# A change to a kernel

A Trainium2 kernel in raw Bass for eight cores. Each change is traced through the code before it is run; then its result is given, and at the end why.

## The inputs

From the reference program:

~~~python
D_MODEL = 1024
BATCH = 16
SEQ = 2048
DEPTH = 1
DEC_BATCH = 128
DEC_SEQ = 8
PAST_LEN = 16384
PAGE_SIZE = 128
N_HEADS = 8
QK_NOPE = 64
QK_ROPE = 32
QK_HEAD = QK_NOPE + QK_ROPE
V_HEAD = 64
Q_LORA = 384
KV_LORA = 256
ROPE_THETA = 10000.0
ATTN_SCALE = QK_HEAD ** -0.5
Q_BLOCK = 128
CONV_DIM = 512
CONV_WIDTH = 3
D_FF = int(math.ceil(8 * D_MODEL / 3 / 256)) * 256
ALPHA = (2.0 * DEPTH) ** 0.25
BETA = (8.0 * DEPTH) ** -0.25
LN_EPS = 1e-5
RMS_EPS = 1e-6
SPLITS = [Q_LORA, Q_LORA + KV_LORA, Q_LORA + KV_LORA + QK_ROPE, Q_LORA + KV_LORA + QK_ROPE + 3 * CONV_DIM]
N_IN = SPLITS[-1] + 2 * D_MODEL
def setup_inputs(seed: int = 0) -> dict:
    key = jax.random.key(seed)
    ks = jax.random.split(key, 32)
    n_pages = PAST_LEN // PAGE_SIZE
    n_pool = -(-5 * DEC_BATCH * n_pages // 4)
    L = DEPTH
    def nrm(k, shape, scale):
        return jax.random.normal(k, shape, jnp.float32) * scale
    page_table = jax.random.permutation(ks[5], n_pool)[:DEC_BATCH * n_pages].reshape(DEC_BATCH, n_pages).astype(jnp.int32)
    return {
        'x_prompt': nrm(ks[0], (BATCH, SEQ, D_MODEL), 1.0),
        'x_sample': nrm(ks[1], (DEC_BATCH, DEC_SEQ, D_MODEL), 1.0),
        'cache_kv_latent': nrm(ks[2], (L, n_pool, PAGE_SIZE, KV_LORA), 1.0),
        'cache_k_rope': nrm(ks[3], (L, n_pool, PAGE_SIZE, QK_ROPE), 1.0),
        'state_conv': nrm(ks[4], (L, DEC_BATCH, CONV_WIDTH - 1, CONV_DIM), 1.0),
        'page_table': page_table,
        'c_prompt': nrm(ks[6], (BATCH, D_MODEL), 1.0),
        'c_sample': nrm(ks[7], (DEC_BATCH, D_MODEL), 1.0),
        'w_ada': nrm(ks[8], (L, D_MODEL, 6 * D_MODEL), 0.5 * D_MODEL ** -0.5),
        'b_ada': nrm(ks[9], (L, 6 * D_MODEL), 0.01),
        'w_in': nrm(ks[10], (L, D_MODEL, N_IN), D_MODEL ** -0.5),
        'q_norm_g': 1.0 + nrm(ks[11], (L, Q_LORA), 0.01),
        'kv_norm_g': 1.0 + nrm(ks[12], (L, KV_LORA), 0.01),
        'w_uq': nrm(ks[13], (L, Q_LORA, N_HEADS * QK_HEAD), Q_LORA ** -0.5),
        'w_ukv': nrm(ks[14], (L, KV_LORA, N_HEADS, QK_NOPE + V_HEAD), KV_LORA ** -0.5),
        'w_oa': nrm(ks[15], (L, N_HEADS * V_HEAD, D_MODEL), BETA * (N_HEADS * V_HEAD) ** -0.5),
        'conv_w': nrm(ks[16], (L, CONV_WIDTH, CONV_DIM), CONV_WIDTH ** -0.5),
        'w_oc': nrm(ks[17], (L, CONV_DIM, D_MODEL), BETA * CONV_DIM ** -0.5),
        'w_o': nrm(ks[18], (L, D_MODEL, D_MODEL), BETA * D_MODEL ** -0.5),
        'ln1_g': 1.0 + nrm(ks[19], (L, D_MODEL), 0.01),
        'ln1_b': nrm(ks[20], (L, D_MODEL), 0.01),
        'w_ff1': nrm(ks[21], (L, D_MODEL, D_FF), D_MODEL ** -0.5),
        'w_ff3': nrm(ks[22], (L, D_MODEL, D_FF), D_MODEL ** -0.5),
        'w_ff2': nrm(ks[23], (L, D_FF, D_MODEL), BETA * D_FF ** -0.5),
        'ln2_g': 1.0 + nrm(ks[24], (L, D_MODEL), 0.01),
        'ln2_b': nrm(ks[25], (L, D_MODEL), 0.01),
    }
~~~

## The kernel

This version passes the check below. Parts that the changes do not touch are left out, as marked.

~~~python
import numpy as np
import ml_dtypes
from contextlib import ExitStack
import concourse.bass as bass
import concourse.mybir as mybir
from concourse.bass_utils import run_bass_kernel_spmd
F32 = mybir.dt.float32
BF16 = mybir.dt.bfloat16
I32 = mybir.dt.int32
AF = mybir.ActivationFunctionType
ALU = mybir.AluOpType
AX = mybir.AxisListType
D = 1024
# ... lines 14 to 18 left out
DFF = 2816
NIN = 4256
DEPTH = 1
ALPHA = (2.0 * DEPTH) ** 0.25
# ... lines 23 to 25 left out
PB, SB, T = 2, 16, 8
# ... lines 27 to 35 left out
TS = 4
SW = 128 * TS
NFC = DFF // 128
# ... lines 39 to 45 stand in the diff
    NST = SEQ // SW
    NS = PB * NST
    NTS = SEQ // 128
# ... lines 49 to 56 left out
    def dtmp(name, shape, dt):
        return nc.dram_tensor(name, list(shape), dt, kind="Internal").ap()
    xp = din("xp", [PB * SEQ, D]); xs = din("xs", [128, D])
# ... lines 60 to 63 left out
    wd = {n: din(n, [a, b]) for n, a, b in WNAMES}
    bada_d = din("b_ada", [1, 6 * D]); badaf_d = din("b_adaf", [128, 16])
    qg_d = din("q_norm_g", [1, QL]); kvg_d = din("kv_norm_g", [1, KVL]); convw_d = din("conv_w", [128, 4, 3])
    lnd = [din(n, [1, D]) for n in ("ln1_g", "ln1_b", "ln2_g", "ln2_b")]
    ropep_d = din("ropep", [128, NTS, 2, QKR]); ropes_d = din("ropes", [128, 2, QKR])
    ident_d = din("ident", [128, 128], BF16); maskc_d = din("maskc", [128, 128], BF16); maskt_d = din("maskt", [128, 128], BF16)
    mnew_d = din("mnew", [128, 240], BF16); ones_d = din("ones", [2, NH * SEQ], BF16)
    yp = dout("yp", [PB * SEQ, D]); ys = dout("ys", [128, D])
    latp = dout("latp", [PB * SEQ, KVL]); krp = dout("krp", [PB * SEQ, QKR]); convp = dout("convp", [PB, 128, 4, 2])
# ... lines 73 to 80 stand in the diff
        off = mark["at"]
        n = 1
        for s in shape[1:]:
            n *= s
        mark["at"] = off + (n * (2 if dt == BF16 else 4) + 31) // 32 * 32
        assert mark["at"] <= nc.sbuf_usable_end, (name, mark["at"])
        return nc.alloc_sbuf_tensor_at("sb_" + name, list(shape), dt, offset=off)
    def sem(name):
        return es.enter_context(nc.semaphore(name))
    ident = sb("ident", [128, 128], BF16); epsr = sb("epsr", [128, 1]); epsl = sb("epsl", [128, 1])
    bst = sb("bst", [128, 2, 6]); mv = sb("mv", [128, TS, 2]); lsd = sb("lsd", [128, TS]); lrs = sb("lrs", [128, TS]); nmr = sb("nmr", [128, TS])
    bst2 = sb("bst2", [128, 2, 6]); mv2 = sb("mv2", [128, TS, 2]); lsd2 = sb("lsd2", [128, TS]); lrs2 = sb("lrs2", [128, TS]); nmr2 = sb("nmr2", [128, TS])
# ... lines 93 to 108 left out
    c_end = mark["at"]
# ... lines 110 to 123 left out
    kv_begin = mark["at"]
    w_kv = sb("w_kv", [128, 2, NH * 128], BF16)
    w1_begin = mark["at"]
    mark["at"] = p_begin
    oTs = sb("oTs", [128, 4, 128], BF16)
# ... lines 129 to 168 left out
    PTb = [sb(f"PTb{i}", [128, 2 * SW], BF16) for i in range(3)]; O = sb("O", [128, TS, NH * VH], BF16); oT = sb("oT", [128, 4, SW], BF16)
    att_end = mark["at"]
# ... lines 171 to 203 stand in the diff
    bank_out = [sem(f"bank_out{i}") for i in range(8)]
    ps_full = sem("ps_full")
# ... lines 206 to 210 left out
    def bank(*k):
        b = bank_of[k]
        return pair[b // 2][:, (b % 2) * 512:(b % 2) * 512 + 512] if b < 6 else one[b - 6][:, :]
    def bank_bf(*k):
        return bank(*k).bitcast(BF16)
    def dbl(*k):
        return pair[bank_of[k] // 2][:, :]
    def dbl_bf(*k):
        return pair[bank_of[k] // 2][:, :].bitcast(BF16)
    def full(*k):
        return ps_full, filled_at[k]
    def freed(*k):
        return bank_out[bank_of[k]], freed_at[k]
# ... lines 224 to 226 left out
    hs_rdy, h_rdy, hT_st = sem("hs_rdy"), sem("h_rdy"), sem("hT_st")
    sq_rdy, sd_rdy, rinv_rdy, nb_rdy, ckv_rdy, lat_st = (sem(n) for n in ("sq_rdy", "sd_rdy", "rinv_rdy", "nb_rdy", "ckv_rdy", "lat_st"))
    krt_rdy, krb_rdy, kr_st = sem("krt_rdy"), sem("krb_rdy"), sem("kr_st")
    qnope_rdy, qr_rdy = sem("qnope_rdy"), sem("qr_rdy")
    cg_rdy, cb_st, cvo_st, us_ld, us_rdy, cvo_rdy = (sem(n) for n in ("cg_rdy", "cb_st", "cvo_st", "us_ld", "us_rdy", "cvo_rdy"))
    k_st, v_st, q_st, q_ld = sem("k_st"), sem("v_st"), sem("q_st"), [sem("q_ld0"), sem("q_ld1")]; k_ld = [sem(f"k_ld{i}") for i in range(NH)]; v_ld = [sem(f"v_ld{i}") for i in range(NH)]
    kv_ones, qrz_zero, qrz_act, qrz_dve, eps_rdy = sem("kv_ones"), sem("qrz_zero"), sem("qrz_act"), sem("qrz_dve"), sem("eps_rdy")
    nm_rdy, pv_done, o_rdy, oT_st = sem("nm_rdy"), sem("pv_done"), sem("o_rdy"), sem("oT_st")
# ... lines 235 to 247 stand in the diff
        return TS if p else 1
    def tile0(p):
# ... lines 250 to 252 left out
    def tiles_a(a):
        return TS if a < NS else 1
# ... lines 255 to 268 left out
    order = [b * NST + q for b in range(PB) for q in range(NST, 0, -1)]
# ... lines 270 to 297 left out
        for _ in steps:
# ... lines 299 to 303 left out
    def group_a(a):
        return a // NST if a < NS else PB
# ... lines 306 to 312 stand in the diff
    def parts_at(k):
        i = place[heads[blks[k][0]][0]]
        if i == 0:
            return []
        a, k0, k1 = MERGES[i - 1], step0[i] + 4, step0[i + 1]
# ... lines 318 to 327 stand in the diff
            if k[0] in SMALL:
                b = small[small_at[0] % len(small)]
# ... lines 330 to 354 left out
        def mm(o, lhs, rhs, KC):
            for kc in range(KC):
                m = h.matmul(o, lhs(kc), rhs(kc), start=kc == 0, stop=kc == KC - 1)
            return m
# ... lines 359 to 616 left out
        def merge(a, mc, part):
# ... lines 618 to 627 left out
            if mc == 0:
                if a == NS:
                    h.wait_ge(oT_ld, 16)
                else:
                    h.wait_ge(*freed("oT", a + 1))
# ... lines 633 to 635 left out
        def h2_transposes(n):
            h.wait_ge(h2_rdy, n + 1)
# ... lines 638 to 668 stand in the diff
            for t in range(tiles_a(a)):
                o = open2("f2", a, t)
                for c in range(2):
# ... lines 672 to 679 stand in the diff
        o = open1("af")
        for mc in range(16):
# ... lines 682 to 684 left out
        for kc in range(2):
# ... lines 686 to 690 left out
        for _ in proj(0):
# ... lines 692 to 721 left out
        for mc in range(8):
            for part in range(3):
# ... lines 724 to 735 stand in the diff
    def act_program(h):
        past, n_up = [], {}
        def up(ins, s):
            ins.then_inc(s, 1)
            n_up[s] = n_up.get(s, 0) + 1
            past.append((s, n_up[s]))
        def out(ins, *k):
            ins.then_inc(freed(*k)[0], 1)
            past.append(freed(*k))
        def after(n=2):
            if len(past) >= n:
                h.wait_ge(*past[-n])
# ... lines 748 to 873 left out
        def merge(a, mc, part):
            if part == 2:
                return
            n = 128 * tiles_a(a)
            h.wait_ge(*full("g", a, mc, part))
            if m_no(a, mc) > 1:
                h.wait_ge(m_rdy, m_no(a, mc) - 1)
            after()
            out(h.activation(out=TG[:, part, 0:n], in_=bank("g", a, mc, part)[:, 0:n], func=AF.Tanh, scale=0.5), "g", a, mc, part)
        def sample_weights(i):
# ... lines 884 to 890 left out
            src = dbl("s", i) if k else bank("s", i)
# ... lines 892 to 904 left out
        up(h.activation(out=cTs[:], in_=cTf[:], func=AF.Silu), c_silu)
        for _ in proj(0):
# ... lines 907 to 912 left out
        for kc in range(8):
# ... lines 914 to 924 left out
        def deviation(n):
            h.wait_ge(mv_rdy, n + 1)
            after()
            t = n % TS
            up(h.activation(out=lsd[:, t:t + 1], in_=mv[:, t, 1:2], func=AF.Sqrt, bias=epsl[:, 0:1], scale=1.0), lsd_rdy)
        def normalise(n):
# ... lines 931 to 958 stand in the diff
                if c == 1 and a:
                    h.wait_ge(mv2_rdy, a)
                    after()
                    up(h.activation(out=lsd2[:, 0:nt], in_=mv2[:, 0:nt, 1], func=AF.Sqrt, bias=epsl[:, 0:1], scale=1.0), lsd2_rdy)
                if a <= NS:
                    n = 128 * tiles_a(a)
                    h.wait_ge(*full("ff", a, c))
                    if c >= 2:
                        h.wait_ge(*freed("ff", a, c - 2))
                    elif a:
# ... lines 969 to 981 stand in the diff
            ins.then_inc(s, 1)
            n_up[s] = n_up.get(s, 0) + 1
            past.append((s, n_up[s]))
        def out(ins, *k):
            ins.then_inc(freed(*k)[0], 1)
            past.append(freed(*k))
        def after(n=2):
            if len(past) >= n:
                h.wait_ge(*past[-n])
        def mul(o, a, b):
            return h.tensor_tensor(out=o, in0=a, in1=b, op=ALU.mult)
        def add(o, a, b):
            return h.tensor_tensor(out=o, in0=a, in1=b, op=ALU.add)
        def copy(o, a):
            return h.tensor_copy(out=o, in_=a)
# ... lines 997 to 1196 left out
        def merge(a, mc, part):
            if part < 2:
                return
            n = 128 * tiles_a(a)
            c = m_no(a, mc) - 1
            h.wait_ge(*freed("g", a, mc, 0))
            h.wait_ge(*freed("g", a, mc, 1))
            h.wait_ge(*full("yy", a, mc))
            after(1)
            out(h.scalar_tensor_tensor(out=TG[:, :, 0:n], in0=TG[:, :, 0:n], scalar=1.0, in1=dbl("yy", a, mc).rearrange("p (g k) -> p g k", k=512)[:, :, 0:n],
                                       op0=ALU.add, op1=ALU.mult), "yy", a, mc)
            if c >= 2:
                h.wait_ge(mT_st[c % 2], 16 * (c // 2))
            after(1)
            up(add(mTc[c % 2][:, 0:n], TG[:, 0, 0:n], TG[:, 1, 0:n]), m_rdy)
# ... lines 1212 to 1288 left out
        up(h.tensor_scalar_add(out=adaF[:, 8:16, :], in0=adaF[:, 8:16, :], scalar1=1.0), adaf_rdy)
        for kc in range(2):
# ... lines 1291 to 1294 left out
        for kc in range(8):
# ... lines 1296 to 1302 left out
        for _ in proj(0):
# ... lines 1304 to 1308 left out
        for kc in range(2):
# ... lines 1310 to 1312 left out
        for half in range(2):
            h.wait_ge(bada_ld, 32 * (half + 1))
            for v in range(3):
                for c in range(2):
# ... lines 1317 to 1321 left out
                    src = dbl("at", half, v, c)
                    if half == 1 and c == 0:
                        out(h.scalar_tensor_tensor(out=adst[k % 2][:], in0=src, scalar=1.0, in1=badat[c][:], op0=ALU.add, op1=ALU.add), "at", half, v, c)
# ... lines 1325 to 1335 left out
                    sample_max(i + 1)
                sample_values(i)
# ... lines 1338 to 1361 stand in the diff
            after()
# ... lines 1363 to 1382 stand in the diff
                if a <= NS:
                    n = 128 * tiles_a(a)
                    h.wait_ge(silu_rdy, NFC * a + c + 1)
# ... lines 1386 to 1425 stand in the diff
        h.memset(epsl[:], LN_EPS).then_inc(eps_rdy, 1)
        h.wait_ge(eps_rdy, 2)
        h.memset(gkbc[:, KVL:LAT], 1.0).then_inc(eps_rdy, 1)
        for kc in range(8):
            h.dma_start(out=wada[:, kc, :], in_=wd["w_ada"][kc * 128:(kc + 1) * 128, 0:2 * D]).then_inc(wada_ld, 16)
        for kc in range(8):
            h.dma_start(out=w_in1[:, kc, :], in_=wd["w_in"][kc * 128:(kc + 1) * 128, 0:GATE0]).then_inc(w1_ld, 16)
        for kc in range(3):
            h.dma_start(out=w_uq[:, kc, :], in_=wd["w_uq"][kc * 128:(kc + 1) * 128, :]).then_inc(w1_ld, 16)
        for kc in range(2):
# ... lines 1436 to 1439 left out
        for half in range(2):
            h.wait_ge(*(full("at", 0, 2, 1) if half else full("af")))
            for kc in range(8):
                h.dma_start(out=wada[:, kc, :], in_=wd["w_ada"][kc * 128:(kc + 1) * 128, (half + 1) * 2 * D:(half + 2) * 2 * D]).then_inc(wada_ld, 16)
# ... lines 1444 to 1447 left out
        weights = [(w_g, kc, wd["w_in"][kc * 128:(kc + 1) * 128, GATE0:NIN]) for kc in range(8)]
        weights += [(w, kc, wd[n][kc * 128:(kc + 1) * 128, :]) for w, n in ((w_oa, "w_oa"), (w_oc, "w_oc")) for kc in range(4)]
# ... lines 1450 to 1455 stand in the diff
            if n >= n_first and weights:
                if n == n_first:
                    h.wait_ge(*freed("qb", NS, TS - 1))
                    h.wait_ge(*freed("b", NS, 3))
                    h.wait_ge(cb_st, 16 * (NS + 1))
                    h.wait_ge(k_st, 16 * 9 * NS)
                    h.wait_ge(v_st, 16 * NS)
                    h.wait_ge(q_st, 16 * NS)
# ... lines 1464 to 1469 stand in the diff
                    h.wait_ge(*full("pv", unit_of_page((m - NXB) // 2)))
                h.indirect_dma_start(out=Xb[m % NXB][:, :], out_offset=None, in_=pool_d[g][:, :],
# ... lines 1472 to 1477 stand in the diff
        h.wait_ge(o_rdy, NS * NH)
        h.wait_ge(*full("oT", order[-1]))
# ... lines 1480 to 1490 stand in the diff
            if s is pool_step:
                n_step[0] += 1
                h.wait_ge(pool_step, n_step[0])
        h.wait_ge(ln1_ld, 32)
        for n in range(NROW):
            a, t = rows_of(n)
            if t == 0 and (a == 0 or group_a(a) != group_a(a - 1)):
                h.wait_ge(ada_ld, 32 * (group_a(a) + 1))
                step(h.tensor_tensor(out=ptmp[:], in0=G2[:], in1=ln1[:, 1, :], op=ALU.mult))
                step(h.tensor_tensor(out=B2[:], in0=B2[:], in1=ptmp[:], op=ALU.add))
                step(h.tensor_tensor(out=G2[:], in0=G2[:], in1=ln1[:, 0, :], op=ALU.mult))
# ... lines 1502 to 1524 stand in the diff
                     (gkbc[:, 0:KVL], kvg_d.partition_broadcast(128)), (convw[:], convw_d), (ropep[:], ropep_d), (ropes[:], ropes_d), (badaf[:], badaf_d), (ptT[0:NPG, :], pt_d)):
            h.dma_start(out=o, in_=i).then_inc(const_ld, 16)
        def x_load(p):
            for kc in range(8):
# ... lines 1529 to 1531 left out
                if p:
                    src = xpT[kc * 128:(kc + 1) * 128, (p - 1) * SW:p * SW]
                else:
                    src = xsT[kc * 128:(kc + 1) * 128, :]
# ... lines 1536 to 1600 left out
        def merge_store(a, mc):
            n = 128 * tiles_a(a)
            c = m_no(a, mc) - 1
            h.wait_ge(m_rdy, c + 1)
            h.dma_start(out=mT_d[a, :, mc, 0:n], in_=mTc[c % 2][:, 0:n]).then_inc(mT_st[c % 2], 16)
# ... lines 1606 to 1631 left out
        for a, mc, part in parts_at(len(blks) - 1):
            if part == 2:
                merge_done(a, mc)
        def x_rows(t_, a, t):
            return t_[a * SW + t * 128:a * SW + (t + 1) * 128, :]
        def gate_row_load(g):
            h.dma_start(out=g1bc[:], in_=ada_d[g, :, 0:D]).then_inc(g1_ld, 16)
        def rows_load(g):
            for o, c in ((B2, 1), (G2, 2)):
                h.dma_start(out=o[:], in_=ada_d[g, :, c * D:(c + 1) * D]).then_inc(ada_ld, 16)
        def out_load(a):
# ... lines 1643 to 1665 stand in the diff
        gate_row_load(0)
        rows_load(0)
# ... lines 1668 to 1734 stand in the diff
            pe_program(h)
        @block.scalar
        def _(h):
            act_program(h)
        @block.vector
        def _(h):
            dve_program(h)
        @block.gpsimd
        def _(h):
            pool_program(h)
        @block.sync
        def _(h):
# ... lines 1747 to 1755 left out
def run(inputs, SEQ, NPG, NPOOL, PAST):
# ... lines 1757 to 1770 left out
    mc = np.where(np.arange(128)[None, :] <= np.arange(128)[:, None], 0.0, NEG).astype(np.float32)
# ... lines 1772 to 1784 left out
    xp = f(inputs["x_prompt"]); xs = f(inputs["x_sample"]); ptab = f(inputs["page_table"]).astype(np.int32)
# ... lines 1786 to 1797 left out
    R = res.results
# ... lines 1799 to 1807 left out
    SEQ = inputs["x_prompt"].shape[1]
# ... lines 1809 to 1811 left out
~~~

## The check

Each version is built for the chip and then run in the instruction-level simulator with its race detector on. The run must end, and the outputs must be finite and agree with the reference within bounds. A version can fail by a data race, a semaphore race, a deadlock, NaN or inf, wrong values, a read of memory that it has not written, or a refusal by the build. The simulator fills memory that was never written with NaN and refuses most reads of bytes that still belong to an earlier tile. The race detector takes semaphore waits and drains, with what follows from them, as order. Queue order serves between TensorE's matmuls and transposes, except in the row-tile case below; on another engine it does not order a compute instruction's write after an earlier compute instruction's read, whatever the distance. It also counts as data races, when nothing orders them, two engines on one PSUM bank and 32-partition quadrant, reads included; two matmuls from different row tiles of one tiling mode into one bank and quadrant; and two Pool instructions in which different Q7 cores both read or both write the same 16 partitions, the cores being counted from each operand's start partition. A wait on an engine's compute instruction covers its earlier compute instructions. Most reads of SBUF or PSUM bytes last written under another tensor's name are refused, padding included.

## Change 1, to the kernel above

~~~diff
--- before.py
+++ after.py
@@ -39,7 +39,9 @@
 NFG = NFC // 2
 NXB = 6
 NXR = 3
-LAG = 4
+NR = 8
+NH2 = 3
+NWR = 3
 WNAMES = (("w_ada", D, 6 * D), ("w_in", D, NIN), ("w_uq", QL, NH * QKH), ("w_ukv", KVL, NH * 128), ("w_oa", NH * VH, D),
           ("w_oc", CD, D), ("w_o", D, D), ("w_ff1", D, DFF), ("w_ff3", D, DFF), ("w_ff2", DFF, D))
 def build(SEQ, NPG, NPOOL):
@@ -73,8 +75,8 @@
     lats = dout("lats", [128, KVL]); krs = dout("krs", [128, QKR]); convs = dout("convs", [128, 4, SB, 2])
     hT_d = dtmp("hT_d", [NS + 1, 128, 8, SW], BF16); oT_d = dtmp("oT_d", [128, 4, 128], BF16); mT_d = dtmp("mT_d", [NS + 1, 128, 8, SW], BF16)
     qT_d = dtmp("qT_d", [NS, QKH, NH, SW], BF16); K_d = dtmp("K_d", [PB, QKH, NH, SEQ], BF16); V_d = dtmp("V_d", [PB, 128, NH, NTS * (VH + 1)], BF16)
-    cbT_d = dtmp("cbT_d", [NS + 1, 128, 4, SW], BF16); h2T_d = dtmp("h2T_d", [NS + 1, 128, 8, SW], BF16)
-    x1_d = dtmp("x1_d", [PB * SEQ + 128, D], F32); ada_d = dtmp("ada_d", [3, 128, 4 * D], F32)
+    cbT_d = dtmp("cbT_d", [NS + 1, 128, 4, SW], BF16)
+    w13_d = dtmp("w13_d", [NFG, 128, 2, 8, 256], BF16); ada_d = dtmp("ada_d", [3, 128, 4 * D], F32)
     base = (nc.sbuf_base + 191) // 64 * 64
     mark = {"at": base}
     def sb(name, shape, dt=F32):
@@ -171,33 +173,37 @@
     w_g = sb("w_g", [128, 8, 2 * D], BF16); w_oa = sb("w_oa", [128, 4, D], BF16); w_oc = sb("w_oc", [128, 4, D], BF16)
     TG = sb("TG", [128, 2, SW])
     mark["at"] = c_end
-    w_o = sb("w_o", [128, 8, D], BF16); mT = [sb(f"mT{i}", [128, 8, SW], BF16) for i in range(2)]
-    R = [sb(f"R{i}", [128, D]) for i in range(TS)]; tmp = sb("tmp", [128, D]); ptmp = sb("ptmp", [128, D])
-    assert mark["at"] <= kv_begin
+    w_o = sb("w_o", [128, 8, D], BF16)
+    mT = sb("mT", [128, 8, SW], BF16)
+    r_begin = mark["at"]
+    R = [sb(f"R{i}", [128, D]) for i in range(NR)]; ptmp = sb("ptmp", [128, D])
+    assert mark["at"] <= kv_begin - 1024
+    mark["at"] = kv_begin
+    ln2 = [sb("ln2g", [128, D])]
+    assert mark["at"] <= w1_begin
     mark["at"] = w1_begin
+    tmp = sb("tmp", [128, D]); h2 = [sb(f"h2_{i}", [128, D], BF16) for i in range(NH2)]
     g1bc = sb("g1bc", [128, D]); G2 = sb("G2", [128, D]); B2 = sb("B2", [128, D]); ln1 = sb("ln1", [128, 2, D])
-    h2 = [sb(f"h2_{i}", [128, D], BF16) for i in range(2)]; h2T = [sb(f"h2T{i}", [128, 8, 128], BF16) for i in range(2)]
-    row_end = mark["at"]
-    NEARLY, NMID = 5, 10
-    w_f = {}
-    def ff_group(g):
-        for n in ("f1", "f3"):
-            w_f[n, g] = sb(f"w_{n}_{g}", [128, 8, 256], BF16)
+    h2Tb = sb("h2Tb", [128, 8, SW], BF16); w_f = [sb(f"w_f{i}", [128, 2, 8, 256], BF16) for i in range(NWR)]; SIL = [sb(f"SIL{i}", [128, SW]) for i in range(2)]
+    assert mark["at"] <= att_end - 8192
+    ln2 += [sb("ln2b", [128, D])]
+    aT = []
+    def more_aT(end):
+        while len(aT) < NFC and mark["at"] + 2 * SW <= end:
+            aT.append(sb(f"aT{len(aT)}", [128, SW], BF16))
+    more_aT(att_end)
+    mark["at"] = att_end
+    w_f2 = sb("w_f2", [128, NFC, D], BF16); g2bc = sb("g2bc", [128, D])
+    more_aT(nc.sbuf_usable_end)
     mark["at"] = b_begin
-    h2Tb = sb("h2Tb", [128, 8, SW], BF16); SIL = [sb(f"SIL{i}", [128, SW]) for i in range(2)]
-    w_f2 = sb("w_f2", [128, NFC, D], BF16)
-    RB = [sb(f"RB{i}", [128, D]) for i in range(TS)]; tmpB = sb("tmpB", [128, D])
-    ln2 = [sb("ln2g", [128, D]), sb("ln2b", [128, D])]; ln1b = [sb("ln1g", [128, D]), sb("ln1b", [128, D])]; g2bc = sb("g2bc", [128, D])
-    for g in range(NMID, NFG):
-        ff_group(g)
-    assert mark["at"] >= row_end
-    for g in range(NEARLY):
-        ff_group(g)
-    assert mark["at"] <= att_end - 8192
-    ff_group(NEARLY)
-    aT = sb("aT", [128, NFC, SW], BF16)
-    for g in range(NEARLY + 1, NMID):
-        ff_group(g)
+    more_aT(c_end)
+    assert len(aT) == NFC
+    mark["at"] = c_end
+    w_fo = [sb(f"w_fo{i}", [128, 2, 8, 256], BF16) for i in range(2)]
+    w_fm = sb("w_fm", [128, 2, 8, 256], BF16)
+    mark["at"] = r_begin + 4 * D
+    w_fr = sb("w_fr", [128, 2, 8, 256], BF16)
+    w_slot = w_f + w_fo + [w_fm, w_fr]
     pair = [es.enter_context(nc.psum_tensor(f"ps_pair{i}", [128, 1024], F32)) for i in range(3)]
     one = [es.enter_context(nc.psum_tensor(f"ps_one{i}", [128, 512], F32)) for i in range(2)]
     acc = one[1]
@@ -235,13 +241,13 @@
     xb_ld = [sem(f"xb_ld{i}") for i in range(NXB)]
     s_negm, s_corr, s_ol = sem("s_negm"), sem("s_corr"), sem("s_ol")
     wg_ld, wk_ld, v_ones, wo_ld, ln1_ld, ada_ld = (sem(n) for n in ("wg_ld", "wk_ld", "v_ones", "wo_ld", "ln1_ld", "ada_ld"))
-    hc_ld, oT_ld, mT_st, mT_ld = sem("hc_ld"), sem("oT_ld"), [sem("mT_st0"), sem("mT_st1")], [sem("mT_ld0"), sem("mT_ld1")]
-    m_rdy, mv_rdy, lsd_rdy, nmr_rdy, xh_rdy = (sem(n) for n in ("m_rdy", "mv_rdy", "lsd_rdy", "nmr_rdy", "xh_rdy")); x1_st = [sem(f"x1_st{t}") for t in range(TS)]
-    h2_rdy, h2T_st, pool_step = sem("h2_rdy"), [sem("h2T_st0"), sem("h2T_st1")], sem("pool_step")
-    fw_ld = [sem(f"fw_ld{g}") for g in range(NFG)]; f2_ld = sem("f2_ld")
-    hb_ld, g2_ld, ln2_ld, ln1b_ld, g1_ld = sem("hb_ld"), sem("g2_ld"), sem("ln2_ld"), sem("ln1b_ld"), sem("g1_ld")
+    hc_ld, oT_ld, mT_st, mT_ld = sem("hc_ld"), sem("oT_ld"), [sem("mT_st0"), sem("mT_st1")], sem("mT_ld")
+    m_rdy, mv_rdy, lsd_rdy, nmr_rdy, xh_rdy = (sem(n) for n in ("m_rdy", "mv_rdy", "lsd_rdy", "nmr_rdy", "xh_rdy"))
+    h2_rdy, pool_step, gb_rdy = sem("h2_rdy"), sem("pool_step"), sem("gb_rdy")
+    w13_st = sem("w13_st"); fw_ld = [sem(f"fw_ld{i}") for i in range(len(w_slot))]; f2_ld = sem("f2_ld")
+    g2_ld, ln2_ld, g1_ld = sem("g2_ld"), sem("ln2_ld"), sem("g1_ld")
     silu_rdy, mv2_rdy, lsd2_rdy, nmr2_rdy, xh2_rdy, y_rdy = (sem(n) for n in ("silu_rdy", "mv2_rdy", "lsd2_rdy", "nmr2_rdy", "xh2_rdy", "y_rdy"))
-    y_st = [sem(f"y_st{t}") for t in range(TS)]; xr_ld = [sem(f"xr_ld{t}") for t in range(TS)]; xb2_ld = [sem(f"xb2_ld{t}") for t in range(TS)]
+    y_st = [sem(f"y_st{i}") for i in range(NR)]; xr_ld = [sem(f"xr_ld{i}") for i in range(NR)]
     dve_step, act_step = sem("dve_step"), sem("act_step")
     NCONST = 11
     def tiles(p):
@@ -306,7 +312,6 @@
     NROW = NS * TS + 1
     MERGES = [p - 1 for p in order] + [NS]
     LAST = MERGES[NS - 1]
-    H2_LATE = {1 + 2 * i: NROW - LAG + i for i in range(LAG)}
     step0 = [blk_no[i * NH, 0] for i in range(NS)] + [len(blks)]
     def m_no(a, mc):
         return 8 * MERGES.index(a) + mc + 1
@@ -318,10 +323,21 @@
         if k < k0:
             return []
         return [(a, i // 3, i % 3) for i in range(24 * (k - k0) // (k1 - k0), 24 * (k + 1 - k0) // (k1 - k0))]
-    def parts_after_row(n):
-        return [(NS, n, i) for i in range(3)] if n < 8 else []
     def rows_of(n):
         return n // TS, n % TS
+    def row_at(a, c):
+        t = (c - 10) // 3
+        return (a + 1) * TS + t if c >= 10 and c % 3 == 1 and t < TS and (a + 1) * TS + t < NROW else None
+    def turned_after(a, t):
+        return [n for n in ((a + 1) * TS + i for i in ((0, 1), (2,), (3,), ())[t]) if n < NROW]
+    def w_use(a, g):
+        if a < NS or g < 3:
+            k = NFG * a + g
+            return k % NWR, k // NWR + 1
+        if g < 7:
+            return NWR + g - 3, 1
+        k = NFG * a + g - 4
+        return k % NWR, k // NWR + 1
     SMALL = ("krT", "qb", "mr", "xr", "pt", "pv", "ol", "h2T")
     def pe_program(h):
         def open1(*k):
@@ -638,31 +654,32 @@
             open1("h2T", n)
             o = bank_bf("h2T", n)
             for j in range(8):
-                m = h.transpose(o[:, j * 128:(j + 1) * 128], h2[n % 2][:, j * 128:(j + 1) * 128], ident[:])
+                m = h.transpose(o[:, j * 128:(j + 1) * 128], h2[n % NH2][:, j * 128:(j + 1) * 128], ident[:])
             filled(m)
         def out_row(n):
             a, t = rows_of(n)
             if n == 0:
                 h.wait_ge(wo_ld, 16 * 8)
             if t == 0:
-                h.wait_ge(mT_ld[a % 2], 16 * (a // 2 + 1))
+                h.wait_ge(mT_ld, 16 * (a + 1))
             o = open2("wo", n)
             for c in range(2):
-                m = mm(o[:, c * 512:(c + 1) * 512], lambda kc: mT[a % 2][:, kc, t * 128:(t + 1) * 128], lambda kc: w_o[:, kc, c * 512:(c + 1) * 512], 8)
+                m = mm(o[:, c * 512:(c + 1) * 512], lambda kc: mT[:, kc, t * 128:(t + 1) * 128], lambda kc: w_o[:, kc, c * 512:(c + 1) * 512], 8)
             filled(m)
         def ffn_up(a):
             n = 128 * tiles_a(a)
-            h.wait_ge(hb_ld, 16 * (a + 1))
+            for t in range(tiles_a(a)):
+                h.wait_ge(*freed("h2T", a * TS + t))
             for c in range(NFC):
-                if a == 0 and c % 2 == 0:
-                    h.wait_ge(fw_ld[c // 2], 32)
+                i, v = w_use(a, c // 2)
+                if c % 2 == 0:
+                    h.wait_ge(fw_ld[i], 16 * v)
                 o = open2("ff", a, c)
-                for i, w in enumerate(("f1", "f3")):
-                    wt = w_f[w, c // 2]
-                    m = mm(o[:, i * 512:i * 512 + n], lambda kc: wt[:, kc, (c % 2) * 128:(c % 2) * 128 + 128], lambda kc: h2Tb[:, kc, 0:n], 8)
+                for f in range(2):
+                    m = mm(o[:, f * 512:f * 512 + n], lambda kc: w_slot[i][:, f, kc, (c % 2) * 128:(c % 2) * 128 + 128], lambda kc: h2Tb[:, kc, 0:n], 8)
                 filled(m)
-                if a == 0 and c in H2_LATE:
-                    h2_transposes(H2_LATE[c])
+                if row_at(a, c) is not None:
+                    out_row(row_at(a, c))
         def ffn_down(a):
             if a == 0:
                 h.wait_ge(f2_ld, 16 * 11)
@@ -672,8 +689,10 @@
                     for k in range(NFC):
                         if t == 0 and c == 0:
                             h.wait_ge(*freed("ff", a, k))
-                        m = h.matmul(o[:, c * 512:(c + 1) * 512], aT[:, k, t * 128:(t + 1) * 128], w_f2[:, k, c * 512:(c + 1) * 512], start=k == 0, stop=k == NFC - 1)
+                        m = h.matmul(o[:, c * 512:(c + 1) * 512], aT[k][:, t * 128:(t + 1) * 128], w_f2[:, k, c * 512:(c + 1) * 512], start=k == 0, stop=k == NFC - 1)
                 filled(m)
+                for n in turned_after(a, t):
+                    h2_transposes(n)
         h.wait_ge(const_ld, 16 * NCONST)
         h.wait_ge(c_silu, 1)
         h.wait_ge(wada_ld, 16 * 8)
@@ -724,12 +743,13 @@
                 merge(LAST, mc, part)
             if mc == 0:
                 sample_out()
-        for n in range(NROW):
-            out_row(n)
-            for part in parts_after_row(n):
-                merge(*part)
-            if n >= LAG:
-                h2_transposes(n - LAG)
+            if mc >= 4:
+                out_row(mc - 4)
+        for t in range(TS):
+            for mc in (2 * t, 2 * t + 1):
+                for part in range(3):
+                    merge(NS, mc, part)
+            h2_transposes(t)
         for a in range(NS + 1):
             ffn_up(a)
             ffn_down(a)
@@ -931,28 +951,31 @@
             t = n % TS
             h.wait_ge(nmr_rdy, n + 1)
             after()
-            up(h.activation(out=R[t][:], in_=R[t][:], func=AF.Identity, scale=lrs[:, t:t + 1], bias=nmr[:, t:t + 1]), xh_rdy)
+            up(h.activation(out=R[n % NR][:], in_=R[n % NR][:], func=AF.Identity, scale=lrs[:, t:t + 1], bias=nmr[:, t:t + 1]), xh_rdy)
         def h2_out(n):
+            t = n % TS
             h.wait_ge(*full("h2T", n))
-            if n >= 2:
-                h.wait_ge(h2T_st[n % 2], 16 * (n // 2))
-            after()
-            out(h.copy(out=h2T[n % 2][:].rearrange("p k q -> p (k q)"), in_=bank_bf("h2T", n)), "h2T", n)
+            after()
+            out(h.copy(out=h2Tb[:, :, t * 128:(t + 1) * 128], in_=bank_bf("h2T", n).rearrange("p (k q) -> p k q", q=128)), "h2T", n)
+        def normalise2(a, t):
+            h.wait_ge(nmr2_rdy, a + 1)
+            after()
+            r = R[(a * TS + t) % NR]
+            up(h.activation(out=r[:], in_=r[:], func=AF.Identity, scale=lrs2[:, t:t + 1], bias=nmr2[:, t:t + 1]), xh2_rdy)
         for mc in range(8):
             for part in range(3):
                 merge(LAST, mc, part)
-        for n in range(NROW):
-            for part in parts_after_row(n):
-                merge(*part)
-            deviation(n)
-            if n >= 1:
-                normalise(n - 1)
-            if n >= LAG:
-                h2_out(n - LAG)
-        def normalise2(a, t):
-            h.wait_ge(nmr2_rdy, a + 1)
-            after()
-            up(h.activation(out=RB[t][:], in_=RB[t][:], func=AF.Identity, scale=lrs2[:, t:t + 1], bias=nmr2[:, t:t + 1]), xh2_rdy)
+            if mc > 4:
+                normalise(mc - 5)
+            if mc >= 4:
+                deviation(mc - 4)
+        for t in range(TS):
+            for mc in (2 * t, 2 * t + 1):
+                for part in range(3):
+                    merge(NS, mc, part)
+            if t == 0:
+                normalise(TS - 1)
+            h2_out(t)
         for a in range(NS + 2):
             nt = tiles_a(a - 1) if a else 0
             for c in range(NFC):
@@ -969,13 +992,16 @@
                         h.wait_ge(*freed("ff", a - 1, NFC - 2 + c))
                     after()
                     up(h.activation(out=SIL[c % 2][:, 0:n], in_=dbl("ff", a, c)[:, 0:n], func=AF.Silu), silu_rdy)
-                    if a == 0:
-                        if c == 0:
-                            normalise(NROW - 1)
-                        if c in H2_LATE:
-                            h2_out(H2_LATE[c])
-                if c % 2 == 1 and 3 <= c < 3 + 2 * nt:
-                    normalise2(a - 1, (c - 3) // 2)
+                if c % 2 == 0 and 2 <= c < 2 + 2 * nt:
+                    normalise2(a - 1, (c - 2) // 2)
+                if c >= 1 and row_at(a, c - 1) is not None:
+                    deviation(row_at(a, c - 1))
+                if c >= 2 and row_at(a, c - 2) is not None:
+                    normalise(row_at(a, c - 2))
+            if a <= NS:
+                for t in range(tiles_a(a)):
+                    for n in turned_after(a, t):
+                        h2_out(n)
     def dve_program(h):
         past, n_up = [], {}
         def up(ins, s=dve_step):
@@ -1338,24 +1364,24 @@
         sample_max(0)
         weave((y for p in range(1, NS + 1) for y in proj(p)), third, 0, H_PROJ, Y_PROJ)
         weave(attention(), third, H_PROJ, N_THIRD, Y_ATT)
-        for mc in range(8):
-            for part in range(3):
-                merge(LAST, mc, part)
-            if mc == 0:
-                h.wait_ge(*full("of"))
-                after()
-                out(copy(oTs[:, :, :], bank("of").rearrange("p (c q) -> p c q", q=128)), "of")
         def stats(r, b, m, s):
             for i in range(2):
                 after(1 if i == 0 else 2)
                 up(h.bn_stats(out=b[:, i, :], in_=r[:, i * 512:(i + 1) * 512]))
             after(1)
             up(h.bn_aggr(out=m, in_=b[:].rearrange("p a b -> p (a b)")), s)
-        def scale_and_shift(nt, m, sd_, rs, nm_, s):
-            after()
-            up(h.reciprocal(out=rs[:, 0:nt], in_=sd_[:, 0:nt]))
+        def row_in(n):
+            a, t = rows_of(n)
+            r = R[n % NR]
+            h.wait_ge(*full("wo", n))
+            if t == 0:
+                h.wait_ge(g1_ld, 16 * (group_a(a) + 1))
+            h.wait_ge(xr_ld[n % NR], 16 * (n // NR + 1))
             after(1)
-            up(h.scalar_tensor_tensor(out=nm_[:, 0:nt], in0=m[:, 0:nt, 0], scalar=-1.0, in1=rs[:, 0:nt], op0=ALU.mult, op1=ALU.mult), s)
+            out(h.scalar_tensor_tensor(out=tmp[:], in0=dbl("wo", n), scalar=0.5, in1=g1bc[:], op0=ALU.mult, op1=ALU.mult), "wo", n)
+            after(1)
+            up(h.scalar_tensor_tensor(out=r[:], in0=r[:], scalar=ALPHA, in1=tmp[:], op0=ALU.mult, op1=ALU.add))
+            stats(r, bst, mv[:, t, :], mv_rdy)
         def row_scale(n):
             t = n % TS
             h.wait_ge(lsd_rdy, n + 1)
@@ -1363,20 +1389,47 @@
             up(h.reciprocal(out=lrs[:, t:t + 1], in_=lsd[:, t:t + 1]))
             after(1)
             up(h.scalar_tensor_tensor(out=nmr[:, t:t + 1], in0=mv[:, t, 0:1], scalar=-1.0, in1=lrs[:, t:t + 1], op0=ALU.mult, op1=ALU.mult), nmr_rdy)
-        for n in range(NROW):
-            a, t = rows_of(n)
-            h.wait_ge(*full("wo", n))
-            if t == 0:
-                h.wait_ge(g1_ld, 16 * (group_a(a) + 1))
-            h.wait_ge(xr_ld[t], 16 * (a + 1))
+        def residual(n):
+            r = R[n % NR]
+            h.wait_ge(h2_rdy, n + 1)
+            for g, f in ((0, mul), (1, add)):
+                after(1)
+                up(f(r[:], r[:], ln1[:, g, :]))
+        def final_scale(a):
+            nt = tiles_a(a)
+            h.wait_ge(lsd2_rdy, a + 1)
+            after()
+            up(h.reciprocal(out=lrs2[:, 0:nt], in_=lsd2[:, 0:nt]))
             after(1)
-            out(h.scalar_tensor_tensor(out=tmp[:], in0=dbl("wo", n), scalar=0.5, in1=g1bc[:], op0=ALU.mult, op1=ALU.mult), "wo", n)
+            up(h.scalar_tensor_tensor(out=nmr2[:, 0:nt], in0=mv2[:, 0:nt, 0], scalar=-1.0, in1=lrs2[:, 0:nt], op0=ALU.mult, op1=ALU.mult), nmr2_rdy)
+        def final(n):
+            r = R[n % NR]
+            h.wait_ge(xh2_rdy, n + 1)
+            if n == 0:
+                h.wait_ge(ln2_ld, 32)
+            after()
+            up(mul(r[:], r[:], ln2[0][:]))
             after(1)
-            up(h.scalar_tensor_tensor(out=R[t][:], in0=R[t][:], scalar=ALPHA, in1=tmp[:], op0=ALU.mult, op1=ALU.add))
-            stats(R[t], bst, mv[:, t, :], mv_rdy)
-            for part in parts_after_row(n):
-                merge(*part)
-            row_scale(n)
+            up(add(r[:], r[:], ln2[1][:]), y_rdy)
+        for mc in range(8):
+            for part in range(3):
+                merge(LAST, mc, part)
+            if mc == 0:
+                h.wait_ge(*full("of"))
+                after()
+                out(copy(oTs[:, :, :], bank("of").rearrange("p (c q) -> p c q", q=128)), "of")
+            if mc > 4:
+                row_scale(mc - 5)
+            if mc >= 4:
+                row_in(mc - 4)
+        for t in range(TS):
+            for mc in (2 * t, 2 * t + 1):
+                for part in range(3):
+                    merge(NS, mc, part)
+                if mc == 0:
+                    row_scale(TS - 1)
+        for i in range(2):
+            h.wait_ge(mT_st[i], 16 * (m_no(NS, 7) // 2))
         for a in range(NS + 2):
             nprev = tiles_a(a - 1) if a else 0
             for c in range(NFC):
@@ -1386,40 +1439,28 @@
                     if a and c == 0:
                         h.wait_ge(*full("f2", a - 1, nprev - 1))
                     after()
-                    out(mul(aT[:, c, 0:n], SIL[c % 2][:, 0:n], dbl("ff", a, c)[:, 512:512 + n]), "ff", a, c)
-                    if a == 0 and c in (9, 11):
-                        g = ln1b[(c - 9) // 2]
-                        h.wait_ge(ln1b_ld, 32)
-                        after(1)
-                        up(h.tensor_scalar(out=g[:], in0=g[:], scalar1=ALPHA, scalar2=None, op0=ALU.mult))
-                    if c >= 12 and c % 2 == 0 and (c - 12) // 2 < tiles_a(a):
-                        t = (c - 12) // 2
-                        h.wait_ge(xb2_ld[t], 16 * (a + 1))
-                        after(1)
-                        up(mul(RB[t][:], RB[t][:], ln1b[0][:]))
-                        after(1)
-                        up(add(RB[t][:], RB[t][:], ln1b[1][:]))
+                    out(mul(aT[c][:, 0:n], SIL[c % 2][:, 0:n], dbl("ff", a, c)[:, 512:512 + n]), "ff", a, c)
                 if a and c == 1:
-                    h.wait_ge(lsd2_rdy, a)
-                    scale_and_shift(nprev, mv2, lsd2, lrs2, nmr2, nmr2_rdy)
-                if c % 2 == 1 and 5 <= c < 5 + 2 * nprev:
-                    t = (c - 5) // 2
-                    h.wait_ge(xh2_rdy, (a - 1) * TS + t + 1)
-                    h.wait_ge(ln2_ld, 32)
-                    after()
-                    up(mul(RB[t][:], RB[t][:], ln2[0][:]))
-                    after(1)
-                    up(add(RB[t][:], RB[t][:], ln2[1][:]), y_rdy)
+                    final_scale(a - 1)
+                if c % 2 == 1 and 3 <= c < 3 + 2 * nprev:
+                    final((a - 1) * TS + (c - 3) // 2)
+                if a <= NS and c % 2 == 0 and 2 <= c < 2 + 2 * tiles_a(a):
+                    residual(a * TS + (c - 2) // 2)
+                if c >= 1 and row_at(a, c - 1) is not None:
+                    row_in(row_at(a, c - 1))
+                if c >= 2 and row_at(a, c - 2) is not None:
+                    row_scale(row_at(a, c - 2))
             if a <= NS:
                 for t in range(tiles_a(a)):
+                    r = R[(a * TS + t) % NR]
                     h.wait_ge(*full("f2", a, t))
                     if t == 0:
                         h.wait_ge(g2_ld, 16 * (group_a(a) + 1))
                     after(1)
-                    out(mul(tmpB[:], dbl("f2", a, t), g2bc[:]), "f2", a, t)
+                    out(mul(tmp[:], dbl("f2", a, t), g2bc[:]), "f2", a, t)
                     after(1)
-                    up(add(RB[t][:], RB[t][:], tmpB[:]))
-                    stats(RB[t], bst2, mv2[:, t, :], mv2_rdy if t == tiles_a(a) - 1 else dve_step)
+                    up(h.scalar_tensor_tensor(out=r[:], in0=r[:], scalar=ALPHA, in1=tmp[:], op0=ALU.mult, op1=ALU.add))
+                    stats(r, bst2, mv2[:, t, :], mv2_rdy if t == tiles_a(a) - 1 else dve_step)
     def pool_program(h):
         h.memset(epsr[:], RMS_EPS).then_inc(eps_rdy, 1)
         h.wait_ge(eps_rdy, 1)
@@ -1450,6 +1491,11 @@
         def weight_load():
             w, kc, src = weights.pop(0)
             h.dma_start(out=w[:, kc, :], in_=src).then_inc(wg_ld, 16)
+        casts = [(g, i) for g in range(NFG) for i in range(2)]
+        def cast():
+            g, i = casts.pop(0)
+            src = wd["w_ff3" if i else "w_ff1"]
+            h.dma_start(out=w13_d[g, :, i], in_=src.rearrange("(k p) n -> p k n", p=128)[:, :, g * 256:(g + 1) * 256]).then_inc(w13_st, 16)
         n_first = page_unit(H_PROJ // 3) + 3
         for n in range(NPU):
             pr, g = n // NU, n % NU
@@ -1464,6 +1510,8 @@
                     h.wait_ge(cvo_st, 16 * (PB + 1))
                 weight_load()
                 weight_load()
+            elif n >= n_first and casts:
+                cast()
             for a in range(2):
                 m = 2 * n + a
                 if m >= NXB:
@@ -1472,6 +1520,8 @@
                                      in_offset=bass.IndirectOffsetOnAxis(ap=ptT[0:NPG, 2 * pr + a:2 * pr + a + 1], axis=0)).then_inc(xb_ld[m % NXB], 16)
         while weights:
             weight_load()
+        while casts:
+            cast()
         h.wait_ge(*full("pv", unit_of_page(NPU - 3)))
         for kc in range(2):
             h.dma_start(out=w_kv2[:, kc, :], in_=wd["w_ukv"][kc * 128:(kc + 1) * 128, :]).then_inc(wk_ld, 16)
@@ -1480,11 +1530,6 @@
         h.wait_ge(*freed("of"))
         for kc in range(8):
             h.dma_start(out=w_o[:, kc, :], in_=wd["w_o"][kc * 128:(kc + 1) * 128, :]).then_inc(wo_ld, 16)
-        def ff_load(g):
-            for n in ("f1", "f3"):
-                h.dma_start(out=w_f[n, g][:], in_=wd["w_f" + n].rearrange("(k p) n -> p k n", p=128)[:, :, g * 256:(g + 1) * 256]).then_inc(fw_ld[g], 16)
-        for g in range(NEARLY):
-            ff_load(g)
         n_step = [0]
         def step(ins, s=pool_step):
             ins.then_inc(s, 1)
@@ -1502,23 +1547,14 @@
             h.wait_ge(xh_rdy, n + 1)
             if n:
                 h.wait_ge(h2_rdy, n)
-            step(h.tensor_tensor(out=ptmp[:], in0=R[t][:], in1=G2[:], op=ALU.mult))
-            if n >= 2:
-                h.wait_ge(*full("h2T", n - 2))
-            step(h.tensor_tensor(out=h2[n % 2][:], in0=ptmp[:], in1=B2[:], op=ALU.add), h2_rdy)
-            if n == 8:
+            step(h.tensor_tensor(out=ptmp[:], in0=R[n % NR][:], in1=G2[:], op=ALU.mult))
+            if n >= NH2:
+                h.wait_ge(*full("h2T", n - NH2))
+            step(h.tensor_tensor(out=h2[n % NH2][:], in0=ptmp[:], in1=B2[:], op=ALU.add), h2_rdy)
+            if n == TS - 1:
                 h.wait_ge(*full("yy", NS, 7))
-                for g in range(NEARLY, NMID):
-                    ff_load(g)
-        h.wait_ge(*full("h2T", NROW - 1))
-        for t in range(TS):
-            h.wait_ge(x1_st[t], 16 * ((NROW - t + TS - 1) // TS))
-        h.wait_ge(h2T_st[0], 16 * ((NROW + 1) // 2))
-        h.wait_ge(h2T_st[1], 16 * (NROW // 2))
-        for g in range(NMID, NFG):
-            ff_load(g)
-        for k in range(11):
-            h.dma_start(out=w_f2[:, 2 * k:2 * k + 2, :], in_=wd["w_ff2"].rearrange("(k p) n -> p k n", p=128)[:, 2 * k:2 * k + 2, :]).then_inc(f2_ld, 16)
+                for k in range(11):
+                    h.dma_start(out=w_f2[:, 2 * k:2 * k + 2, :], in_=wd["w_ff2"].rearrange("(k p) n -> p k n", p=128)[:, 2 * k:2 * k + 2, :]).then_inc(f2_ld, 16)
     def sp_program(h):
         h.dma_start(out=cTf[:], in_=cT_d).then_inc(c_ld, 16)
         for o, i in ((ident[:], ident_d), (maskc[:], maskc_d), (maskt[:], maskt_d), (mnew[:], mnew_d), (qgbc[:], qg_d.partition_broadcast(128)),
@@ -1643,23 +1679,19 @@
             n = 128 * tiles_a(a)
             for c in range(m_no(a, 6) - 1, m_no(a, 7)):
                 h.wait_ge(mT_st[c % 2], 16 * (c // 2 + 1))
-            if a >= 2:
-                h.wait_ge(*full("wo", (a - 2) * TS + TS - 1))
-            h.dma_start(out=mT[a % 2][:, :, 0:n], in_=mT_d[a, :, :, 0:n]).then_inc(mT_ld[a % 2], 16)
+            if a:
+                h.wait_ge(*full("wo", a * TS - 1))
+            h.dma_start(out=mT[:, :, 0:n], in_=mT_d[a, :, :, 0:n]).then_inc(mT_ld, 16)
         def row_load(n):
             a, t = rows_of(n)
-            if a:
-                h.wait_ge(h2_rdy, n - TS + 1)
-                h.wait_ge(x1_st[t], 16 * a)
-            h.dma_start(out=R[t][:], in_=x_rows(xp, a, t) if a < NS else xs).then_inc(xr_ld[t], 16)
-        def x1_store(n):
+            h.dma_start(out=R[n % NR][:], in_=x_rows(xp, a, t) if a < NS else xs).then_inc(xr_ld[n % NR], 16)
+        def y_store(n):
             a, t = rows_of(n)
-            h.wait_ge(xh_rdy, n + 1)
-            h.dma_start(out=x_rows(x1_d, a, t), in_=R[t][:]).then_inc(x1_st[t], 16)
-        def h2T_store(n):
-            a, t = rows_of(n)
-            h.wait_ge(*freed("h2T", n))
-            h.dma_start(out=h2T_d[a, :, :, t * 128:(t + 1) * 128], in_=h2T[n % 2][:]).then_inc(h2T_st[n % 2], 16)
+            h.wait_ge(y_rdy, n + 1)
+            h.dma_start(out=x_rows(yp, a, t) if a < NS else ys, in_=R[n % NR][:]).then_inc(y_st[n % NR], 16)
+        def w_load(a, g):
+            i, v = w_use(a, g)
+            h.dma_start(out=w_slot[i][:], in_=w13_d[g]).then_inc(fw_ld[i], 16)
         h.wait_ge(o_rdy, NS * NH)
         for i in range(2):
             h.dma_start(out=ln1[:, i, :], in_=lnd[i].partition_broadcast(128)).then_inc(ln1_ld, 16)
@@ -1668,67 +1700,62 @@
         merge_store(LAST, 0)
         h.wait_ge(*freed("of"))
         h.dma_start(out=oT_d, in_=oTs[:]).then_inc(oT_st, 16)
+        out_load(0)
+        h.wait_ge(oT_st, 16)
         for n in range(TS):
             row_load(n)
-        out_load(0)
-        out_load(1)
         for mc in range(1, 8):
             merge_store(LAST, mc)
         merge_load(NS)
-        for n in range(NROW + LAG):
-            a, t = rows_of(n)
-            if n < NROW:
-                for b, mc, part in parts_after_row(n):
-                    if part == 2:
-                        merge_store(b, mc)
-                if t == TS - 1 and a + 2 <= NS:
-                    out_load(a + 2)
-                if t == TS - 1 and group_a(a + 1) != group_a(a):
-                    h.wait_ge(mv_rdy, n + 1)
-                    gate_row_load(group_a(a + 1))
-            if 0 < n <= NROW:
-                x1_store(n - 1)
-            if n >= LAG:
-                h2T_store(n - LAG)
-            m = n - 2
-            if 0 <= m < NROW:
-                if m + TS < NROW:
-                    row_load(m + TS)
-                if m % TS == TS - 1 and group_a(m // TS + 1) != group_a(m // TS):
-                    h.wait_ge(h2_rdy, m + 1)
-                    rows_load(group_a(m // TS + 1))
-            if n == NROW - 1:
-                h.wait_ge(*full("yy", NS, 7))
-                h.dma_start(out=h2Tb[:], in_=h2T_d[0]).then_inc(hb_ld, 16)
-        for t in range(TS):
-            h.wait_ge(x1_st[t], 16 * ((NROW - t + TS - 1) // TS))
-        h.wait_ge(h2T_st[0], 16 * ((NROW + 1) // 2))
-        h.wait_ge(h2T_st[1], 16 * (NROW // 2))
-        for i in range(2):
-            h.dma_start(out=ln1b[i][:], in_=lnd[i].partition_broadcast(128)).then_inc(ln1b_ld, 16)
+        h.wait_ge(w13_st, 16 * 2 * NFG)
+        for g in range(NWR):
+            w_load(0, g)
+        for mc in range(8):
+            merge_store(NS, mc)
+        for n in range(TS, NR):
+            row_load(n)
+        out_load(1)
+        h.dma_start(out=g2bc[:], in_=ada_d[0, :, 3 * D:4 * D]).then_inc(g2_ld, 16)
         for i in range(2):
             h.dma_start(out=ln2[i][:], in_=lnd[2 + i].partition_broadcast(128)).then_inc(ln2_ld, 16)
         for a in range(NS + 2):
-            if a <= NS:
-                n = 128 * tiles_a(a)
-                if a:
-                    h.wait_ge(*full("ff", a - 1, NFC - 1))
-                    h.dma_start(out=h2Tb[:, :, 0:n], in_=h2T_d[a, :, :, 0:n]).then_inc(hb_ld, 16)
-            for t in range(TS):
-                if a and t < tiles_a(a - 1):
-                    h.wait_ge(y_rdy, (a - 1) * TS + t + 1)
-                    h.dma_start(out=x_rows(yp, a - 1, t) if a - 1 < NS else ys, in_=RB[t][:]).then_inc(y_st[t], 16)
-                if a <= NS and t < tiles_a(a):
-                    if a:
-                        h.wait_ge(y_st[t], 16 * a)
-                    h.dma_start(out=RB[t][:], in_=x_rows(x1_d, a, t)).then_inc(xb2_ld[t], 16)
-            if a <= NS and (a == 0 or group_a(a) != group_a(a - 1)):
-                if a:
+            nprev = tiles_a(a - 1) if a else 0
+            new = 0 < a <= NS and group_a(a) != group_a(a - 1)
+            for c in range(NFC):
+                if new and c == 1:
                     h.wait_ge(mv2_rdy, a)
-                h.dma_start(out=g2bc[:], in_=ada_d[group_a(a), :, 3 * D:4 * D]).then_inc(g2_ld, 16)
-        h.wait_ge(y_st[0], 16 * (NS + 1))
-        for t in range(1, TS):
-            h.wait_ge(y_st[t], 16 * NS)
+                    h.dma_start(out=g2bc[:], in_=ada_d[group_a(a), :, 3 * D:4 * D]).then_inc(g2_ld, 16)
+                g = c // 2 + NWR
+                if c % 2 and a < NS:
+                    h.wait_ge(*full("ff", a, c))
+                    w_load(a + g // NFG, g % NFG)
+                if c % 2 and a == NS and g + 4 < NFG:
+                    h.wait_ge(*full("ff", a, c))
+                    w_load(a, g + 4)
+                if c % 2 == 1 and 3 <= c < 3 + 2 * nprev:
+                    n = (a - 1) * TS + (c - 3) // 2
+                    y_store(n)
+                if c % 2 == 0 and 4 <= c < 4 + 2 * nprev:
+                    n = (a - 1) * TS + (c - 4) // 2
+                    if n + NR < NROW:
+                        h.wait_ge(y_st[n % NR], 16 * (n // NR + 1))
+                        row_load(n + NR)
+            if a + 2 <= NS:
+                out_load(a + 2)
+                if group_a(a + 2) != group_a(a + 1):
+                    h.wait_ge(mv_rdy, (a + 2) * TS)
+                    gate_row_load(group_a(a + 2))
+                    h.wait_ge(h2_rdy, (a + 2) * TS)
+                    rows_load(group_a(a + 2))
+            if a == NS - 1:
+                h.wait_ge(*full("wo", NROW - 1))
+                for g in (3, 4, 5):
+                    w_load(NS, g)
+                for n in ((NS - 2) * TS + 1, (NS - 2) * TS + 2):
+                    h.wait_ge(y_st[n % NR], 16 * (n // NR + 1))
+                w_load(NS, 6)
+        for i in range(NR):
+            h.wait_ge(y_st[i], 16 * ((NROW - i + NR - 1) // NR))
     with nc.Block() as block:
         @block.tensor
         def _(h):
~~~

### Trace

Step 1. Hunks in order.
- Constants: `NR=8`, `NH2=3`, `NWR=3`.
- DRAM: h2T_d and x1_d go, `w13_d` comes.
- SBUF map: single mT, R[8], ptmp, ln2 split, tmp/h2/h2Tb/w_f/SIL at w1_begin, aT as 22 tiles, w_fo/w_fm/w_fr over w_o, mT and R[1..2].
- Semaphores: single mT_ld, w13_st, fw_ld per slot, y_st and xr_ld per R slot.
- Helpers row_at, turned_after, w_use.
- PE, ACT and DVE: rows 0-3 move between the LAST merges, later rows into ffn_up, transposes into ffn_down; x1 stays in R.
- Pool: casts to w13_d, w_f2 loaded after row 3. SP: new load and store order.

Step 2. Sizes, with SEQ 2048: NS=8, NROW=33, NFG=11. One slot is 2·8·256·2 = 8192 B. w_o is 16384 B, so two w_fo fill it exactly; w_fm fills mT (8192 B). `r_begin + 4 * D` is the start of R[1], and 8192 B covers R[1] and R[2]. w_f2 (45056) plus g2bc (4096) is 49152 B from att_end, exactly w_g+w_oa+w_oc; TG lies after that. The asserts for kv_begin and `len(aT) == NFC` rest on omitted allocations, so their totals cannot be formed.

Step 3. Do the weight slots line up? w_use gives k=11a+g, slot k%3. SP loads k+3 after `full("ff", a, c)` with c odd, when group k is consumed. For a=7, c=17,19,21 load (8,0),(8,1),(8,2) = k 88,89,90, slots 1,2,0. Groups 3-6 of a=8 use slots 3-6, version 1. Groups 7-10 are k=91..94, slots 1,2,0,1, loaded after c=1,3,5,7 of a=8; k=94 replaces k=91, group 7, yet c=7 only completes group 3.

Step 4. That last remark needs care. Slot 1 holds k=88 (g=0), then k=91 (g=7), then k=94 (g=10). SP issues (8,10) when `g + 4 < NFG` with g=6, i.e. c=7, after waiting only `full("ff", 8, 7)`. PE reads group 7 from slot 1 at c=14 and 15. Nothing SP waits for between the load of (8,7) at c=1 and the load of (8,10) at c=7 includes ff(8,14). The interposed waits are ff(8,3), ff(8,5), ff(8,7), `y_rdy` for rows 28-30 and y_st; `y_rdy` comes from final() in DVE iterations c=3,5,7, which need only earlier ff chunks. Is k right? `k = NFG * a + g - 4`: g=7 gives 91, 91%3=1, version 31; g=10 gives 94, 94%3=1, version 32. The collision is real.

Step 5. Could the order of uses save it? At c=1 (8,7) goes to slot 1, since group 0 sat there. At c=3 (8,8), k=92, slot 2, replaces group 1. At c=5 (8,9), k=93, slot 0, replaces group 2. At c=7 (8,10) should replace group 3 by the one-behind rule, but group 3 sits in slot 3 (w_o's bytes), outside the ring. The ring has three slots for four late groups, so (8,10) must wait for group 7, ff(8,15). No printed wait provides it.

Step 6. What follows at run time? Two DMA writes go to w_f[1] from SP: (8,7) and (8,10). No wait on fw_ld[1] stands between them on SP. Does PE progress imply that the first landed? PE waits fw_ld[1] ≥ 16·31 only at c=14, later than ff(8,7). So the two writes are unordered, and the Trainium skill's DMA page says that two DMAs on one queue are not ordered against each other. PE's reads at c=14,15 are also unordered with the second write. Both increments go to fw_ld[1] too, so the wait for 496 can be met by increments of either DMA, as that page warns for two DMAs in flight sharing a semaphore. Data-wise group 7 would be computed with group 10's weights.

Step 7. Does the class depend on smaller sizes? With NS=4, k=44+g-4 gives 47 and 50, both slot 2; the collision stays for every NS.

Step 8. Rows and R. row_in(n) uses slot n%8; row_load(n+8) follows `y_st[n % NR]`. At a=7, c=4, row 32 enters slot 0 after row 24's store. w_fr follows the stores of rows 25 and 26, slots 1 and 2, each at count 64. PE finished w_o and mT by `full("wo", NROW - 1)`. These are closed.

Step 9. h2 ring: Pool row 7 waits `full("h2T", 4)`, which PE does after f2(0,0); PE needs h2_rdy 6 for rows 4 and 5 only, so no cycle. h2Tb is overwritten after `full("h2T", n)`, later on PE than all ff of tile a, and ffn_up waits freed h2T.

Step 10. NS merges and rows 0-3: ACT normalise(3) waits DVE `row_scale(TS - 1)`, which follows merge mc=0 and needs deviation(3) of the LAST loop. Closed. SP's w13_st wait is 352 = 22·16, and all casts are issued before Pool's later waits. mTc reads end through DVE's two mT_st waits at 16·36 each, before aT is written.

Step 11. g2bc reload follows mv2_rdy, and g1bc and G2/B2 follow mv_rdy and h2_rdy. Final y_st counts are 80 for slot 0 and 64 for the rest, matching the rows.

Step 12. Weighing. The fault of step 4 exists on every schedule: SP issues (8,10) into w_f[1] without waiting for (8,7) to land or be read. Both a memory race on w_f[1] and a mixed count on fw_ld[1] follow. The detector could meet the data race as soon as the second DMA's write appears unordered with the first, at issue around c=7, before PE's wait at c=14 is evaluated. A semaphore report or wrong values are the second possibilities. No build check is seen to refuse it. Forecast: a data race.

Verdict before the run: it fails with a data race (chance of passing: 4 in 100).

### Result

The version failed with a data race.

~~~text
RaceCondition: Single-core race (core 0)
WRITE(sb_w_f1_191) without proper synchronization with prior op WRITE(sb_w_f1_191) that updates fw_ld1 to 496, but this WRITE only waited on fw_ld1 >= 480. Both are SDMA packets (numbered per (queue, engine) ring, over the whole run, in the order their producers registered them): prior is packets on HWDGE queue of SP (qSPDynamicHW) engines 0,1,2,3,4,5,6,7,8,9,10,11,12,13,14,15 (#542 on engine 0); current is packets on HWDGE queue of SP (qSPDynamicHW) engines 0,1,2,3,4,5,6,7,8,9,10,11,12,13,14,15 (#547 on engine 0): same ring (engine 0), but no packet from #542 up to (not including) #547 carrie [cut]
Prior Instruction I-49634 :  SP DMACopy out=[dt.bfloat16@sb_w_f1_191_set:[[4096, 128], [1, 4096]]] in=[dt.bfloat16@w13_d_set+3670016:[[4096, 128], [1, 4096]]] queue=qSPDynamicHW mode=Copy oob_is_err=True cce_op=AluOpType.bypass single_packet=False ant_dge_precooked=True  update:S[fw_ld1]+=16
Current Instruction I-49644 :  SP DMACopy out=[dt.bfloat16@sb_w_f1_191_set:[[4096, 128], [1, 4096]]] in=[dt.bfloat16@w13_d_set+5242880:[[4096, 128], [1, 4096]]] queue=qSPDynamicHW mode=Copy oob_is_err=True cce_op=AluOpType.bypass single_packet=False ant_dge_precooked=True  update:S[fw_ld1]+=16
~~~

## Trying a fix

Step 4 of the trace found this. The prior write, which takes `fw_ld1` to 496, is the load of group 7; the current one, ordered only by >= 480, is group 10. Both fill `w_f1`. Group 10 needs a slot that is free after `full("ff", 8, 7)`, which is group 3's.

~~~diff
--- before.py
+++ after.py
@@ -337,4 +337,6 @@
         if g < 7:
             return NWR + g - 3, 1
+        if g == NFG - 1:
+            return NWR, 2
         k = NFG * a + g - 4
         return k % NWR, k // NWR + 1
~~~

Group 10 now goes to slot 3, `w_fo[0]`, as its second load. SP issues it after `full("ff", 8, 7)`, which follows PE's wait for 16 and its last read of group 3; PE waits for 32 at c=20. Groups 7 to 9 keep slots 1, 2 and 0 with unchanged counts, and no space is added. The counts close, so the main risk is a later fault that the early stop hid, in the last tile or its stores. Chance of passing: 84 in 100.

The patched version passed the check.

The run confirms that group 10 in slot 3 removes the reported race and that no later fault was hidden; the patched version was not run on a chip. It cures the fault and gives up nothing: the load keeps its place after c = 7 and takes no space. "Group 10 needs a slot that is free after `full("ff", 8, 7)`" is too strong: slot 1 would also serve after `full("ff", 8, 15)`.

## Why change 1 failed

The deciding rule comes from the Trainium skill's DMA page: two DMAs through one queue are not ordered, and only a full completion count that has been waited for shows that the first one's data landed.

Before the change every `w_f` group had its own buffer and its own `fw_ld[g]`, was loaded once and was waited for at 32, so no load replaced an earlier group.

A chip would likely be harmed: nothing keeps group 10's weights from replacing group 7's before c = 14 and 15 read them (not run).

The trace in hindsight. The trace's forecast was right. Steps 3 to 6 decided it with slot 1 for k = 91 and 94.

Step 4 is false in "`y_rdy` for rows 28-30 and y_st". In the SP loop the load at c = 7 stands before that trip's `y_store`, so only rows 28 and 29 come between. No y_st wait does either, since 28+8 = 36 fails `n + NR < NROW`. The missing order is unaffected.

Step 6's "would be computed with group 10's weights" is likely, not shown. Its second fault, two loads in flight on `fw_ld[1]`, is gone in the patched version: on `fw_ld[3]` PE waits for the first load before SP issues the second.

Step 2 left the space asserts open on left-out lines. The build reached simulation, so they held.

To carry over. When a buffer ring is bypassed for some uses and resumed, list slot, load trigger and last reader for every late use. A reload must be ordered after the previous occupant's load and its last read; the usual distance in loop trips does not show that.
